# A change to a kernel

A Trainium2 kernel in raw Bass. Each change is traced through the code before it is run; then its result is given, and at the end why.

## The inputs

From the reference program:

~~~python
D_MODEL = 1024
BATCH = 1
SEQ = 512
DEPTH = 1
RET_HEADS = 4
RET_DK = 64
RET_DV = 128
RET_CHUNK = 128
NSA_HEADS = 8
NSA_GROUPS = 2
NSA_HPG = NSA_HEADS // NSA_GROUPS
NSA_DH = 64
CMP_LEN = 32
CMP_STRIDE = 16
CMP_HIDDEN = 128
SLC_LEN = 64
SLC_TOPK = 16
WIN = 512
NSA_QB = 64
D_FF = ((8 * D_MODEL + 3 * 256 - 1) // (3 * 256)) * 256
ROPE_THETA = 10000.0
EPS = 1e-6
NEG = -1e30
FORCE = 1e6
IN_SIZES = (RET_HEADS * RET_DK, RET_HEADS * RET_DK, RET_HEADS * RET_DV, RET_HEADS * RET_DV,
            NSA_HEADS * NSA_DH,
            NSA_GROUPS * NSA_DH, NSA_GROUPS * NSA_DH,
            NSA_GROUPS * NSA_DH, NSA_GROUPS * NSA_DH,
            NSA_GROUPS * NSA_DH, NSA_GROUPS * NSA_DH,
            3 * NSA_HEADS)
IN_COLS = sum(IN_SIZES)
IN_SPLITS = tuple(int(v) for v in np.cumsum(IN_SIZES)[:-1])
MIX_WIDTH = RET_HEADS * RET_DV + NSA_HEADS * NSA_DH
kernel_name = 'hybrid_retention_nsa_block'
_drawn_inputs = setup_inputs
def setup_inputs(seed: int = 0) -> dict:
    key = jax.random.key(seed)
    k = jax.random.split(key, 20)
    def nrm(kk, shape, s):
        return jax.random.normal(kk, shape, jnp.float32) * s
    L, D, DH = DEPTH, D_MODEL, NSA_DH
    return {
        'x': nrm(k[0], (BATCH, SEQ, D), 1.0),
        'c': nrm(k[1], (BATCH, D), 1.0),
        'ln_mix_g': 1.0 + nrm(k[2], (L, D), 0.02),
        'ln_ffn_g': 1.0 + nrm(k[3], (L, D), 0.02),
        'w_ada': nrm(k[4], (L, D, 6 * D), 0.5 * D ** -0.5),
        'b_ada': nrm(k[5], (L, 6 * D), 0.01),
        'w_in': nrm(k[6], (L, D, IN_COLS), D ** -0.5),
        'cmp_pe_k': nrm(k[7], (L, CMP_LEN, DH), 0.02),
        'cmp_w1_k': nrm(k[8], (L, CMP_LEN * DH, CMP_HIDDEN), (CMP_LEN * DH) ** -0.5),
        'cmp_w2_k': nrm(k[9], (L, CMP_HIDDEN, DH), CMP_HIDDEN ** -0.5),
        'cmp_pe_v': nrm(k[10], (L, CMP_LEN, DH), 0.02),
        'cmp_w1_v': nrm(k[11], (L, CMP_LEN * DH, CMP_HIDDEN), (CMP_LEN * DH) ** -0.5),
        'cmp_w2_v': nrm(k[12], (L, CMP_HIDDEN, DH), CMP_HIDDEN ** -0.5),
        'w_out': nrm(k[13], (L, MIX_WIDTH, D), MIX_WIDTH ** -0.5),
        'w_ff_gate': nrm(k[14], (L, D, D_FF), D ** -0.5),
        'w_ff_up': nrm(k[15], (L, D, D_FF), D ** -0.5),
        'w_ff_down': nrm(k[16], (L, D_FF, D), D_FF ** -0.5),
        'ln_final_g': 1.0 + nrm(k[17], (D,), 0.02),
    }
def setup_inputs(seed=0):
    import zlib
    import numpy as np
    out = dict(_drawn_inputs(seed))
    spreads = {}
    factors = {'ln_mix_g': 8.0,
     'ln_ffn_g': 8.0,
     'b_ada': 5.059,
     'cmp_pe_k': 8.0,
     'cmp_w1_k': 4.308,
     'cmp_w2_k': 4.128,
     'cmp_pe_v': 51.091,
     'ln_final_g': 8.009}
    for name, (base, spread) in spreads.items():
        noise = np.random.default_rng([zlib.crc32(name.encode()), seed]).standard_normal(out[name].shape)
        drawn = base * np.exp(spread * noise) if base else spread * noise
        out[name] = jnp.asarray(drawn.astype(out[name].dtype))
    for name, factor in factors.items():
        out[name] = (out[name] * factor).astype(out[name].dtype)
    return out
~~~

## The kernel

This version passes the check below. Parts that the changes do not touch are left out, as marked.

~~~python
from contextlib import ExitStack
import numpy as np
import concourse.bass as bass
from concourse import mybir
F32 = mybir.dt.float32
F32R = mybir.dt.float32r
ALU = mybir.AluOpType
ACT = mybir.ActivationFunctionType
AX = mybir.AxisListType
P = 128
T, D, DFF = 512, 1024, 2816
TT, KT, FT = T // P, D // P, DFF // P
RH, RDK, RDV = 4, 64, 128
NH, NG, HPG, DH = 8, 2, 4, 64
CL, CS, CHID = 32, 16, 128
NC = T // CS - CL // CS + 1
CP = 32
EPS = 1e-6
BIG = 1e30
QSCALE = -(DH ** -0.5)
C_CMP = 2048
C_Q = 1536
C_WIN = 2560
# ... lines 24 to 31 stand in the diff
U0_OUT = U_IN
U0_GU = U0_OUT + U_OUT
U0_DOWN = U0_GU + U_GU
# ... lines 35 to 41 stand in the diff
EARLY = 8
ADA = [1, 0, 2, 4, 3, 5]
ADA_START = 16
# ... lines 45 to 51 stand in the diff
        items += [("early", 4 * q + j) for j in range(4)] + [("w", q)]
    a = ADA_START
# ... lines 54 to 63 stand in the diff
    return items
def block_kernel(nc, x, c, ln_mix_g, ln_ffn_g, w_ada, b_ada, w_in, cmp_pe_k, cmp_w1_k, cmp_w2_k,
                 cmp_pe_v, cmp_w1_v, cmp_w2_v, w_out, w_ff_gate, w_ff_up, w_ff_down, ln_final_g,
# ... lines 67 to 77 left out
    def ada_ops(j):
        return 8 * (j // 2 + 1) - (j + 1) % 2 if j < ADA_START else ADA_OPS + j - ADA_START + 1
    with ExitStack() as ctx:
        KB = 1024
        BASE = 16512
        def at(name, shape, dt, kb):
            return nc.alloc_sbuf_tensor_at(name, shape, dt, offset=BASE + int(kb * KB))
        small_at = [112 * KB + 4128]
        def small(name, shape, dt=F32):
            kb = small_at[0] / KB
            small_at[0] += (4 * int(np.prod(shape[1:])) + 31) // 32 * 32
            return at(name, shape, dt, kb)
# ... lines 90 to 100 left out
        cst = at("cst", [P, K_N], F32, 112)
        R = 122
# ... lines 103 to 107 left out
        QTh = at("QTh", [P, HPG, T], F32R, R)
        QTl = at("QTl", [P, HPG, T], F32R, R + 8)
        KTh = at("KTh", [P, 2, T], F32R, R + 16)
        KTl = at("KTl", [P, 2, T], F32R, R + 20)
# ... lines 112 to 116 left out
        rg = at("rg", [P, TT, RH * RDV], F32, R + 44)
        stage = at("stage", [P, TT, 512], F32, R + 54)
        rot = at("rot", [P, TT, 512], F32, R + 62)
        rt = at("rt", [P, 2, 512], F32, R + 70)
        flat = at("flat", [P, CL * DH], F32, R + 74)
        Pr = at("Pr", [P, 3, T], F32, R + 54)
# ... lines 123 to 128 stand in the diff
        pcT = at("pcT", [P, NG, P], F32, 106)
        tmpo = at("tmpo", [P, T], F32, 107)
        sqj = at("sqj", [P, T], F32, 109)
        wxh = at("wxh", [P, OUT_TAIL, D], F32R, R + 16)
# ... lines 133 to 137 left out
        xb = at("xb", [P, 2, D], F32, R + 76)
        sg = at("sg", [P, 2, T], F32, R + 76)
        h2 = at("h2", [P, 2, 4, P], F32, 108)
        BD = small("BD", [P, NG, HPG * DH])
# ... lines 142 to 149 stand in the diff
        mods = small("mods", [P, 4, KT])
        ones = at("ones", [P, P], F32, R + 52)
        ssq = small("ssq", [P, TT])
        ssq2 = small("ssq2", [P, TT])
# ... lines 154 to 157 left out
        gates = small("gates", [P, TT, 3 * NH])
# ... lines 159 to 164 left out
        ident = cst[:, K_ID:K_ID + P]
        rope = cst[:, K_ROPE:K_ROPE + TT * P].rearrange("p (t n) -> p t n", t=TT)
        cmask = cst[:, K_CMASK:K_CMASK + TT * CP].rearrange("p (t n) -> p t n", t=TT)
        ps = ctx.enter_context(nc.psum_tensor("ps", [P, 8, 512], F32))
        kv_dram = nc.dram_tensor("kv_scratch", (T, 2 * P), F32, kind="Internal").ap()
        def sem(name):
            return ctx.enter_context(nc.semaphore(name))
        raw_in = [sem(f"raw_in{i}") for i in range(RAW)]
        early_in = [sem(f"early_in{i}") for i in range(EARLY)]
        rows_in, biases_in, ident_in, const_in, w1_in, w2_in = sem("rows_in"), sem("biases_in"), sem("ident_in"), sem("const_in"), sem("w1_in"), sem("w2_in")
        bias1_in, bias2_in = sem("bias1_in"), sem("bias2_in")
        gfin_in, decay_in, flat_in = sem("gfin_in"), sem("decay_in"), sem("flat_in")
        x_in = [sem(f"x_in{t}") for t in range(TT)]
        xagain_in, kv_out = sem("xagain_in"), sem("kv_out")
        out_done = [sem(f"out_done{t}") for t in range(TT)]
        w_hi, w_lo, unit_used, ada_used = sem("w_hi"), sem("w_lo"), sem("unit_used"), sem("ada_used")
        ones_set, rowsT, cols_ok, c_silu, mod_sum, mod_read = (sem(n) for n in ("ones_set", "rowsT", "cols_ok", "c_silu", "mod_sum", "mod_read"))
        w_scaled = sem("w_scaled")
        h2b_ok, sqv_done = sem("h2b_ok"), sem("sqv_done")
        h_full = sem("h_full")
        sq_done, xn_done, xT_ps, xT_ok, h_hi, h_lo = (sem(n) for n in ("sq_done", "xn_done", "xT_ps", "xT_ok", "h_hi", "h_lo"))
# ... lines 186 to 191 stand in the diff
        cs_ps, c_pre, c_exp, c_den, c_T, cT_ok, c_o = (sem(n) for n in ("cs_ps", "c_pre", "c_exp", "c_den", "c_T", "cT_ok", "c_o"))
        y_sum, r_s, r_dec, r_y, r_sq, r_norm = (sem(n) for n in ("y_sum", "r_s", "r_dec", "r_y", "r_sq", "r_norm"))
        mixT_ps, mix_hi, mix_lo = (sem(n) for n in ("mixT_ps", "mix_hi", "mix_lo"))
# ... lines 195 to 200 stand in the diff
        def unit(u):
            if u < U0_OUT:
                c0, n = CHUNKS[u // UPC]
                k = 2 * (u % UPC)
# ... lines 205 to 209 left out
            if u < U0_DOWN:
                f, up = divmod(u - U0_GU, 2)
                w = w_ff_up if up else w_ff_gate
                return (w[:, f * P:(f + 1) * P].rearrange("(k p) n -> p k n", p=P),
                        lambda s: s.rearrange("p (k n) -> p k n", k=KT))
# ... lines 215 to 223 stand in the diff
                return wxh[:, k, 0:n], wxl[:, k, 0:n]
            return wh[:, u % SPLIT, 0:n], wl[:, u % SPLIT, 0:n]
        def size(u):
            return 2 * CHUNKS[u // UPC][1] if u < U0_OUT else D
        @block.sync
        def _(sp):
            def refill(n):
                if n >= RAW:
                    kind, j = ring[n - RAW]
                    if kind == "w":
                        sp.wait_ge(w_lo, j + 1)
                    else:
                        sp.wait_ge(ada_used, ada_ops(j))
                kind, j = ring[n]
                slot = n % RAW
                if kind == "w":
                    src, view = unit(j)
                    sp.dma_start(view(raw[:, slot, :]), src).then_inc(raw_in[slot], 16)
# ... lines 242 to 280 left out
        def _(pool):
# ... lines 282 to 305 left out
            for u in range(UNITS):
# ... lines 307 to 314 left out
                if u == 18:
                    pool.wait_ge(mlp1, 1)
                    pool.dma_start(ga2[:, :], b_ada[5 * D:6 * D].partition_broadcast(P)).then_inc(bias2_in, 16)
# ... lines 318 to 321 left out
        def _(a):
# ... lines 323 to 326 left out
                a.wait_ge(act_step, steps[0])
            def wait_used(u):
# ... lines 329 to 337 stand in the diff
                else:
                    a.wait_ge(a_used, u - U0_DOWN + 1)
            def high(u):
                slot, count = place[("w", u)]
                n = size(u)
                a.wait_ge(raw_in[slot], count)
                if U0_GU <= u < U0_GU + SPLIT:
                    wait_used(u - SPLIT - OUT_TAIL)
                elif u >= U0_GU or SPLIT <= u < U0_OUT + SPLIT:
                    wait_used(u - SPLIT)
                if U0_OUT <= u < U0_GU or u >= U0_DOWN:
                    a.wait_ge(w_scaled, u - U0_OUT + 1 if u < U0_GU else U_OUT + u - U0_DOWN + 1)
                a.activation(split(u, n)[0], raw[:, slot, 0:n], ACT.Copy).then_inc(w_hi, 1)
            a.dma_start(cst[:, 0:P], consts[:, 0:P]).then_inc(ident_in, 16)
            a.wait_ge(ones_set, 1)
            for dst, src in ((0, c), (8, ln_mix_g), (16, ln_ffn_g)):
                v = src.rearrange("(r n) -> r n", n=P)
                a.dma_start(rows[dst:dst + v.shape[0], :], v).then_inc(rows_in, 16)
# ... lines 356 to 366 left out
            a.activation(identR[:, :], ident, ACT.Copy).then_inc(consts_r, 1)
            a.wait_ge(const_in, 16)
            a.activation(maskR[:, :], cst[:, K_MASK:K_MASK + P], ACT.Copy).then_inc(consts_r, 1)
            high(0)
            for k in range(KT):
                a.wait_ge(xT_ps, k + 1)
                a.activation(xT[:, k, :], ps[:, k % 4, :], ACT.Copy).then_inc(xT_ok, 1)
            for k in range(KT):
                if k % 2 and k < KT - 1:
                    high(k // 2 + 1)
                a.wait_ge(mod_read, k // 2 + 1)
# ... lines 378 to 380 left out
                a.activation(hf[:, k % 2, :], xT[:, k, :], ACT.Identity, bias=mods[:, 1, k:k + 1],
                             scale=mods[:, 0, k:k + 1]).then_inc(h_full, 1)
                a.wait_ge(h_full, k + 1)
# ... lines 384 to 410 stand in the diff
                    if ch == K_CMP:
                        a.wait_ge(proj_ev, t + 1)
                        a.dma_start(kv_dram[t * P:(t + 1) * P, :], stage[:, t, 0:2 * P]).then_inc(kv_out, 16)
            def load_blocks():
                a.wait_ge(kv_out, 16 * TT)
                a.wait_ge(flat_zero, 1)
                for kv in range(2):
                    for g in range(NG):
                        row = (kv * NG + g) * CP
                        col = (kv * NG + g) * DH
                        src = kv_dram[0:NC * CS, col:col + DH].rearrange("(c l) d -> c l d", l=CS)
                        nxt = kv_dram[CS:(NC + 1) * CS, col:col + DH].rearrange("(c l) d -> c l d", l=CS)
                        dst = flat[row:row + NC, :].rearrange("c (h l d) -> c h l d", h=2, d=DH)
                        a.dma_start(dst[:, 0], src).then_inc(flat_in, 16)
                        a.dma_start(dst[:, 1], nxt).then_inc(flat_in, 16)
# ... lines 426 to 439 stand in the diff
                ins.then_inc(rot_hi, 1)
            for v in range(U_PROJ):
                if v and v % UPC == 0:
                    evacuate(v // UPC - 1)
                if v:
# ... lines 445 to 460 stand in the diff
                b, hd = divmod(n % 16, 8)
                head = hd % NG * HPG + hd // NG
# ... lines 463 to 465 left out
                a.activation(Pr[:, n % 3, 0:w], ps[:, s_bank(n), 0:w], ACT.Exp, bias=mn[:, n % 8:n % 8 + 1], scale=-1.0,
                             accum_out=den[:, i % 2, b, head:head + 1]).then_inc(p_exp, 1)
            def pT_copy(n):
# ... lines 469 to 472 left out
                a.activation(PT[:, n % 2, 0:w], ps[:, 2, 0:w], ACT.Copy).then_inc(pT_ok, 1)
            def mix_high(i):
                a.wait_ge(mixT_ps, i + 1)
                a.activation(hTh[:, :, i * P:(i + 1) * P], ps[:, 6:8, :].rearrange("p b (k q) -> p (b k) q", k=4),
                             ACT.Copy).then_inc(mix_hi, 1)
            def ret_squares(i):
                a.wait_ge(r_y, RH * (i + 1))
                for h in range(RH):
                    ins = a.activation(sqj[:, h * P:(h + 1) * P], ps[:, 7, h * P:(h + 1) * P], ACT.Square,
                                       accum_out=yss[:, h:h + 1])
# ... lines 483 to 494 stand in the diff
                    ret_squares(i - 1)
                if i >= 1 and s == mix_step(i) + 1:
                    mix_high(i - 1)
                if s == 9 and i < TT:
                    a.wait_ge(c_pre, i + 1)
                    a.activation(pc[:, :, :], sc[:, :, :], ACT.Exp, scale=-1.0).then_inc(c_exp, 1)
                if s == 10 and i < TT:
                    a.wait_ge(c_T, i + 1)
                    a.activation(pcT[:, :, :], ps[:, 6, 0:2 * P].rearrange("p (g q) -> p g q", g=NG), ACT.Copy).then_inc(cT_ok, 1)
            a.wait_ge(pv, 16 * TT)
            a.wait_ge(r_norm, TT)
# ... lines 506 to 553 left out
        def _(v_):
# ... lines 555 to 560 left out
            def ada_early(q, ops):
                for o in ops:
# ... lines 563 to 565 left out
                    dst = acc[:, i, 2 * q * P:2 * (q + 1) * P]
                    src = early[:, j % EARLY, 2 * kk * P:2 * (kk + 1) * P]
# ... lines 568 to 572 left out
            def ada(j):
                g, k = divmod(j, KT)
                slot, count = place[("ada", j)]
                if k == 0 and g in (3, 4):
                    d.wait_ge(mod_sum, {3: 4, 4: 6}[g])
                if k == 0 and g == 5:
                    d.wait_ge(mlp1, 1)
                d.wait_ge(raw_in[slot], count)
                dst = acc2[:, :] if g == 5 else acc[:, g % 2, :]
                if k == 0:
                    d.tensor_scalar(dst, raw[:, slot, :], cs[:, k:k + 1], None, ALU.mult).then_inc(ada_used, 1)
                else:
                    d.wait_ge(ada_used, ada_ops(j) - 1)
                    d.scalar_tensor_tensor(dst, raw[:, slot, :], cs[:, k:k + 1], dst, ALU.mult, ALU.add).then_inc(ada_used, 1)
            def mod_columns(n, i, c0, k0, k1, b_off, g_off):
                d.wait_ge(mod_sum, n)
                dst = mods[:, i, k0:k1]
                add = d.tensor_tensor(dst, ps[:, 7, c0:c0 + k1 - k0], cols[:, b_off + k0:b_off + k1], ALU.add)
                if g_off is None:
                    return add
                then(add)
                return d.tensor_tensor(dst, dst, cols[:, g_off + k0:g_off + k1], ALU.mult)
# ... lines 595 to 649 left out
            def rope_chunk(ch, tiles):
                for t in tiles:
                    if TT * ch + t:
                        d.wait_ge(roped, TT * ch + t)
                    d.wait_ge(proj_ev, TT * ch + t + 1)
                    if ch == K_CMP:
                        src = stage[:, t, 2 * P:3 * P].rearrange("p (h x) -> p h x", x=DH)
                        dst = rot[:, t, 0:P].rearrange("p (h x) -> p h x", x=DH)
                        rotate(src, rope[:, t, :], 2, dst).then_inc(roped, 1)
                    elif ch == K_Q:
                        if t == 0:
                            d.wait_ge(rotT, 1)
                        src = stage[:, t, :].rearrange("p (h x) -> p h x", x=DH)
# ... lines 663 to 676 stand in the diff
            def rot_low(n):
# ... lines 678 to 685 stand in the diff
                                                 QTh[:, :, t * P:(t + 1) * P].bitcast(F32), ALU.mult, ALU.subtract)
                ins.then_inc(rot_lo, 1)
            def flat_add(b):
                d.wait_ge(flatT_ps, b + 1)
                for kv in range(2):
                    src = ps[:, 6, :].rearrange("p (j n) -> p j n", j=4)[:, :, kv * 2 * CP:(kv + 1) * 2 * CP]
                    pe_ = cols[:, 56 + 16 * kv + 4 * b:60 + 16 * kv + 4 * b].unsqueeze(2).broadcast_to([P, 4, 2 * CP])
# ... lines 693 to 702 stand in the diff
                d.wait_ge(kc_rot, 1)
                d.wait_ge(ones_set, 3)
                for g in range(NG):
                    for h in range(HPG):
                        ins = d.tensor_copy(BD[CP * h:CP * (h + 1), g, h * DH:(h + 1) * DH],
                                            ps[0:CP, 6, P + g * DH:P + (g + 1) * DH])
# ... lines 709 to 715 stand in the diff
                if v == 8:
                    mod_rows(5, ga1, 0)
                if v == 10:
# ... lines 719 to 734 stand in the diff
                if n >= 8:
                    d.wait_ge(p_exp, n - 7)
# ... lines 737 to 739 left out
            def add_branch(i, b):
# ... lines 741 to 745 left out
                y = mix[:, i % 2, 512:1024]
                d.tensor_tensor(y, y, tmpo[:, :], ALU.add).then_inc(y_sum, 1)
                d.wait_ge(y_sum, 3 * i + b + 1)
# ... lines 749 to 760 stand in the diff
                then(d.tensor_tensor(mnc[:, :], mnc[:, :], gates[:, i, 0:NH], ALU.mult))
                if i == 0:
                    then(d.tensor_scalar(mnc[:, :], mnc[:, :], cst[:, K_VALID:K_VALID + 1], None, ALU.mult))
            def cmp_out(i):
# ... lines 765 to 767 left out
                d.tensor_tensor(heads_view(mix[:, i % 2, 512:1024]), heads_view(ps[:, 7, :]),
                                mnc[:, :].unsqueeze(2).broadcast_to([P, NH, DH]), ALU.mult).then_inc(y_sum, 1)
                d.wait_ge(y_sum, 3 * i + 1)
            def ret_decay(i, h):
# ... lines 772 to 777 left out
                d.tensor_tensor(ats[:, h % 2, 0:w], ps[:, 6, 0:w], decay[:, h, (TT - 1 - i) * P:TT * P], ALU.mult).then_inc(r_dec, 1)
            def ret_var(i):
                d.wait_ge(r_sq, i + 1)
                d.tensor_scalar(yss[:, :], yss[:, :], 1.0 / RDV, EPS, ALU.mult, ALU.add).then_inc(var_ok, 1)
            def ret_norm(i):
# ... lines 783 to 791 stand in the diff
                d.tensor_tensor(hTl[:, :, i * P:(i + 1) * P], ps[:, 6:8, :].rearrange("p b (k q) -> p (b k) q", k=4),
                                hTh[:, :, i * P:(i + 1) * P].bitcast(F32), ALU.subtract).then_inc(mix_lo, 1)
            for n in range(16 * TT + 7):
# ... lines 795 to 810 stand in the diff
                if i >= 1 and s == mix_step(i) + 1:
                    mix_low(i - 1)
# ... lines 813 to 822 left out
            def residual(t):
                d.wait_ge(d_ps, t + 1)
                d.wait_ge(xagain_in, 16 * TT)
                d.tensor_tensor(x1[:, t, :], ps[:, 2 * t:2 * t + 2, :].rearrange("p b n -> p (b n)"), x1[:, t, :], ALU.add).then_inc(x1_ok, 1)
                d.wait_ge(sq2, t + 1)
                d.tensor_scalar(rstd[:, t:t + 1], ssq[:, t:t + 1], 1.0 / D, EPS, ALU.mult, ALU.add).then_inc(var_ok, 1)
# ... lines 829 to 883 left out
        def _(pe):
            mm = pe.matmul
            def product(o, ah_, al_, bh_, bl_, first, last):
                mm(o, ah_, bh_, start=first, stop=False)
                mm(o, ah_, bl_, start=False, stop=False)
                return mm(o, al_, bh_, start=False, stop=last)
# ... lines 890 to 901 left out
            def sum_columns(i, c0, ks):
                for n, k in enumerate(ks):
                    ins = mm(ps[:, 7, c0 + n:c0 + n + 1], acc[:, i, k * P:(k + 1) * P], ones[:, 0:1], start=True, stop=True)
                return ins
            def sum_rows(g, half, bank=7):
                pe.wait_ge(ada_used, ada_ops(KT * (g + 1) - 1))
                src = acc2 if g == 5 else acc[:, g % 2, :]
                mm(ps[:, bank, :], ones[:, :], src[:, half * 512:(half + 1) * 512], start=True, stop=True).then_inc(mod_sum, 1)
            def modulation(q):
                pe.wait_ge(ada_used, 16 * (q + 1))
                if q:
                    pe.wait_ge(mod_read, q)
                sum_columns(0, 4 * q, (2 * q, 2 * q + 1))
                sum_columns(1, 4 * q + 2, (2 * q, 2 * q + 1)).then_inc(mod_sum, 1)
            pe.wait_ge(ones_set, 2)
            modulation(0)
            def flat_transposes(b):
# ... lines 919 to 922 left out
                for j in range(4):
                    ins = pe.transpose(ps[:, 6, j * P:(j + 1) * P], flat[:, (4 * b + j) * P:(4 * b + j + 1) * P], ident)
                ins.then_inc(flatT_ps, 1)
# ... lines 926 to 939 stand in the diff
            for v in range(U_PROJ):
                ch, q = divmod(v, UPC)
                n = CHUNKS[ch][1]
                pe.wait_ge(w_lo, v + 1)
                bh, bl = (w.rearrange("p (k n) -> p k n", k=2) for w in split(v, 2 * n))
                for t in range(TT):
                    if v < UPC - 1 and t == TT // 2:
                        modulation(q + 1)
                    if ch and q == 0:
                        pe.wait_ge(proj_ev, TT * (ch - 1) + t + 1)
                    for kk in range(2):
# ... lines 951 to 953 left out
                        tok = slice(t * P, (t + 1) * P)
                        ins = product(ps[:, t, 0:n], hTh[:, k, tok], hTl[:, k, tok], bh[:, kk, :], bl[:, kk, :], k == 0, k == KT - 1)
# ... lines 956 to 962 stand in the diff
                if v == 7:
                    pe.wait_ge(mod_read, 4)
                    sum_rows(2, 0)
                if v == 9:
                    pe.wait_ge(mod_read, 5)
                    sum_rows(2, 1)
                if v == 13:
                    pe.wait_ge(flatT_ok, 4)
                    pe.wait_ge(w1_in, 32)
                    pe.wait_ge(mod_read, 6)
# ... lines 973 to 977 left out
                if v == 14:
                    pe.wait_ge(mlp1_silu, 1)
                    pe.wait_ge(w2_in, 32)
                    for kv in range(2):
                        for g in range(NG):
# ... lines 983 to 1008 stand in the diff
                product(o, QTh[g0:g1, h, qs], QTl[g0:g1, h, qs], KTh[g0:g1, b, 0:w], KTl[g0:g1, b, 0:w], True, False)
                mm(ps[:, s_bank(n), i * P:w], identR[:, :], maskR[:, :], start=False, stop=True).then_inc(s_ps, 1)
            def transposes(n):
                i = n // 16
                pe.wait_ge(p_exp, n + 1)
# ... lines 1014 to 1030 left out
            def cmp_scores(i):
                if i == 0:
                    pe.wait_ge(kcT_lo, 1)
                    pe.wait_ge(mod_read, 8)
# ... lines 1035 to 1045 stand in the diff
                if h == 0:
                    pe.wait_ge(cT_ok, i + 1)
                if RH * i + h:
# ... lines 1049 to 1053 left out
            def ret_values(i, h):
                pe.wait_ge(r_dec, RH * i + h + 1)
                pe.wait_ge(proj_ev, TT * K_RV + (1 if i == 0 else TT))
                if h == 0:
                    pe.wait_ge(y_sum, 3 * i + 1)
                for j in range(i + 1):
                    ins = mm(ps[:, 7, h * P:(h + 1) * P], ats[:, h % 2, j * P:(j + 1) * P], rv[:, j, h * P:(h + 1) * P],
# ... lines 1061 to 1087 stand in the diff
                    scores(n)
                if 3 <= n <= 16 * TT + 2:
# ... lines 1090 to 1101 stand in the diff
                    mix_transposes(i - 1)
                if s == 8 and i < TT:
# ... lines 1104 to 1199 left out
def shape_constants():
# ... lines 1201 to 1212 left out
    end = np.arange(CP) * CS + CL - 1
    seen = (end[None, :] <= np.arange(T)[:, None]) & (np.arange(CP) < NC)[None, :]
# ... lines 1215 to 1220 stand in the diff
    diff = (TT - 1 - x[None, :] // P) * P + x[None, :] % P - q[:, None]
    dec = np.where(diff[None] >= 0, np.exp(log_g[:, None, None] * np.maximum(diff, 0)[None]), 0.0)
# ... lines 1223 to 1245 left out
~~~

## The check

Each version is built for the chip and then run in the instruction-level simulator with its race detector on. The run must end, and the outputs must be finite and agree with the reference within bounds. A version can fail by a data race, a semaphore race, a deadlock, NaN or inf, wrong values, a read of memory that it has not written, or a refusal by the build. The simulator fills memory that was never written with NaN and refuses most reads of bytes that still belong to an earlier tile.

## Change 1, to the kernel above

~~~diff
--- before.py
+++ after.py
@@ -24,8 +24,8 @@
 C_RQK = 0
 C_RV = 512
 C_RG = 1024
-CHUNKS = [(C_CMP, 512), (C_Q, 512), (C_WIN, 280), (C_RQK, 512), (C_RG, 512), (C_RV, 512)]
-K_CMP, K_Q, K_WIN, K_RQK, K_RG, K_RV = range(6)
+CHUNKS = [(C_CMP, 512), (C_Q, 512), (C_RQK, 512), (C_WIN, 280), (C_RV, 512), (C_RG, 512)]
+K_CMP, K_Q, K_RQK, K_WIN, K_RV, K_RG = range(6)
 UPC = 4
 U_PROJ = UPC * K_RV
 U_IN, U_OUT, U_GU, U_DOWN = UPC * len(CHUNKS), KT, 2 * FT, FT
@@ -35,7 +35,9 @@
 UNITS = U0_DOWN + U_DOWN
 OUT_TAIL = KT // 2
 DOWN_TAIL = 3
-RV_STEPS = 16
+LATE_STEPS = 2 * TT * UPC
+THREE = 36
+assert THREE % 6 == 0 and THREE > LATE_STEPS
 OUT_STEPS = (39, 41, 43, 51)
 SPLIT = 4
 RAW = 7
@@ -45,7 +47,8 @@
 ADA_LATE = 5 * KT
 ADA_OPS = 4 * ADA_START
 K_ID, K_MASK, K_ROPE, K_CMASK, K_VALID, K_CROPE = 0, 128, 256, 768, 896, 900
-K_N = 1028
+K_GROUP = 1028
+K_N = 1030
 def stream():
     items = []
     for q in range(UPC):
@@ -54,10 +57,10 @@
     for u in range(3, UNITS):
         if u > 3:
             items.append(("w", u))
-        if u <= U_PROJ:
-            upto = ADA_START - (-(ADA_LATE - ADA_START) * (u - 2) // (U_PROJ - 2))
+        if u <= U_PROJ + 2:
+            upto = ADA_START - (-(ADA_LATE - ADA_START) * (u - 2) // U_PROJ)
         else:
-            upto = min(KT * len(ADA), a + 2)
+            upto = KT * len(ADA)
         while a < upto:
             items.append(("ada", a))
             a += 1
@@ -123,6 +126,8 @@
         PT = at("PT", [P, 2, T], F32, R + 60)
         mix = at("mix", [P, 2, D], F32, R + 64)
         ats = at("ats", [P, 2, T], F32, R + 72)
+        stage_w = at("stage_w", [P, TT, P], F32, R + 74)
+        rot_w = at("rot_w", [P, TT, P], F32, R + 44)
         decay = at("decay", [P, RH, T], F32, R + 76)
         sc = at("sc", [P, NH, CP], F32, 104)
         pc = at("pc", [P, NH, CP], F32, 105)
@@ -142,8 +147,8 @@
         w2 = small("w2", [P, 2, DH])
         identR = small("identR", [P, P], F32R)
         maskR = small("maskR", [P, P], F32R)
-        KCh = small("KCh", [P, CP], F32R)
-        KCl = small("KCl", [P, CP], F32R)
+        KCh = small("KCh", [P, NG, CP], F32R)
+        KCl = small("KCl", [P, NG, CP], F32R)
         rows = at("rows", [P, P], F32, 108)
         cols = small("cols", [P, 88])
         cs = small("cs", [P, KT])
@@ -186,6 +191,7 @@
         proj_ev, roped, rotT, rot_hi, rot_lo = (sem(n) for n in ("proj_ev", "roped", "rotT", "rot_hi", "rot_lo"))
         flat_zero, flatT_ps, flatT_ok, mlp1, mlp1_silu, mlp2, kc_rot, bd_ok, kcT, kcT_hi, kcT_lo = (
             sem(n) for n in ("flat_zero", "flatT_ps", "flatT_ok", "mlp1", "mlp1_silu", "mlp2", "kc_rot", "bd_ok", "kcT", "kcT_hi", "kcT_lo"))
+        late_ps, rg_ok = sem("late_ps"), sem("rg_ok")
         consts_r, var_ok, rstd_ok = sem("consts_r"), sem("var_ok"), sem("rstd_ok")
         N_X, N_RET, N_X1, N_X2 = 1, 2, 2 + TT, 2 + 2 * TT
         s_ps, s_min, p_exp, p_T, pT_ok, pv = (sem(n) for n in ("s_ps", "s_min", "p_exp", "p_T", "pT_ok", "pv"))
@@ -195,6 +201,7 @@
         o_ps, x1_ok, sq2, xb_ok, xbT, h2_ok, h2_hi, h2_lo = (sem(n) for n in ("o_ps", "x1_ok", "sq2", "xb_ok", "xbT", "h2_ok", "h2_hi", "h2_lo"))
         gate_ps, up_ps, sg_ok, act_ok, a_hi, a_lo, a_used = (sem(n) for n in ("gate_ps", "up_ps", "sg_ok", "act_ok", "a_hi", "a_lo", "a_used"))
         d_ps, x2_ok, sq3, y_ok = (sem(n) for n in ("d_ps", "x2_ok", "sq3", "y_ok"))
+        gates_ok = sem("gates_ok")
         y_ps, y_scaled = sem("y_ps"), sem("y_scaled")
         dve_step, act_step = sem("dve_step"), sem("act_step")
         block = ctx.enter_context(nc.Block())
@@ -215,9 +222,9 @@
             f = u - U0_DOWN
             return w_ff_down[f * P:(f + 1) * P, :], lambda s: s
         def mix_step(i):
-            return 6 if i == 1 else 5
+            return 5 if i == TT - 1 else 6
         def s_bank(n):
-            return n % 2 if n < RV_STEPS + 2 else (0, 1, 3)[n % 3]
+            return n % 2 if n < THREE else (0, 1, 3)[n % 3]
         def split(u, n):
             if U0_OUT + KT - OUT_TAIL <= u < U0_GU:
                 k = u - U0_OUT - KT + OUT_TAIL
@@ -329,9 +336,10 @@
                 if u < U_PROJ:
                     a.wait_ge(unit_used, u + 1)
                 elif u < U0_OUT:
-                    a.wait_ge(o_ps, (TT - 1) * K_RV + TT)
+                    c_, q = divmod(u - U_PROJ, UPC)
+                    a.wait_ge(late_ps, TT * UPC * c_ + (TT - 1) * UPC + q + 1)
                 elif u < U0_GU:
-                    a.wait_ge(unit_used, u + 1 - UPC)
+                    a.wait_ge(unit_used, u + 1 - (U_IN - U_PROJ))
                 elif u < U0_DOWN:
                     f, up = divmod(u - U0_GU, 2)
                     a.wait_ge(up_ps if up else gate_ps, f + 1)
@@ -384,27 +392,28 @@
                 a.activation(hTh[:, k, :], hf[:, k % 2, :], ACT.Copy).then_inc(h_hi, 1)
             def evacuate(ch, tiles=range(TT)):
                 for t in tiles:
-                    if ch == K_RV or t < TT - 1:
+                    if ch >= K_RV:
+                        a.wait_ge(late_ps, (TT * (ch - K_RV) + t + 1) * UPC)
+                    elif t < TT - 1:
                         a.wait_ge(o_ps, (TT - 1) * ch + t + 1)
                     else:
                         a.wait_ge(unit_used, UPC * (ch + 1))
+                    if K_CMP < ch < K_RV:
+                        a.wait_ge(roped, TT * (ch - 1) + t + 1)
                     if ch == K_CMP:
                         a.activation(stage[:, t, 0:384], ps[:, t, 0:384], ACT.Copy)
                         ins = a.activation(V[:, t, 0, :], ps[:, t, 384:512], ACT.Copy)
                     elif ch == K_Q:
-                        a.wait_ge(roped, t + 1)
                         a.wait_ge(kv_out, 16 * TT)
                         ins = a.activation(stage[:, t, :], ps[:, t, :], ACT.Copy)
                     elif ch == K_WIN:
-                        a.wait_ge(roped, TT + t + 1)
-                        a.activation(stage[:, t, 0:P], ps[:, t, 0:P], ACT.Copy)
+                        a.activation(stage_w[:, t, :], ps[:, t, 0:P], ACT.Copy)
                         a.activation(V[:, t, 1, :], ps[:, t, P:2 * P], ACT.Copy)
                         ins = a.activation(gates[:, t, :], ps[:, t, 2 * P:2 * P + 3 * NH], ACT.Tanh, scale=0.5)
                     elif ch == K_RQK:
-                        a.wait_ge(roped, 2 * TT + t + 1)
                         ins = a.activation(stage[:, t, :], ps[:, t, :], ACT.Copy)
                     elif ch == K_RG:
-                        ins = a.activation(rg[:, t, :], ps[:, t, :], ACT.Silu)
+                        ins = a.activation(rg[:, t, :], ps[:, 3, :], ACT.Tanh, scale=0.5)
                     else:
                         ins = a.activation(rv[:, t, :], ps[:, 3, :], ACT.Copy)
                     ins.then_inc(proj_ev, 1)
@@ -426,14 +435,14 @@
             def rot_high(n):
                 a.wait_ge(rotT, n + 1)
                 src = ps[:, 4 + n % 2, :]
-                if n == 0 or n == 5:
-                    ins = a.activation(KTh[:, n // 5, :], src, ACT.Copy)
+                if n == 0 or n == 9:
+                    ins = a.activation(KTh[:, n // 9, :], src, ACT.Copy)
                 elif n < 5:
                     t = n - 1
                     ins = a.activation(QTh[:, :, t * P:(t + 1) * P], src.rearrange("p (h q) -> p h q", h=HPG),
                                        ACT.Copy, scale=QSCALE)
                 else:
-                    t = n - 6
+                    t = n - 5
                     v = src.rearrange("p (h q) -> p h q", h=4)
                     a.activation(rqT[:, :, t * P:(t + 1) * P], v[:, 0:2], ACT.Copy)
                     ins = a.activation(rkT[:, :, t * P:(t + 1) * P], v[:, 2:4], ACT.Copy, scale=RDK ** -0.5)
@@ -445,16 +454,15 @@
                     high(v + 3)
                 if v == 5:
                     load_blocks()
-                for n in {7: [0], 10: [1, 2], 12: [3, 4], 15: [5], 18: [6, 7], 19: [8, 9]}.get(v, []):
+                for n in {7: [0], 10: [1, 2], 12: [3, 4], 14: [5, 6]}.get(v, []):
                     rot_high(n)
                 if v == 14:
                     a.wait_ge(mlp1, 1)
                     a.activation(hs[:, :, :], ps[:, 7, 0:4 * CP].rearrange("p (i n) -> p i n", i=2), ACT.Silu).then_inc(mlp1_silu, 1)
-                if v == 18:
-                    a.wait_ge(kcT, 1)
-                    a.activation(KCh[:, :], ps[:, 7, 0:CP], ACT.Copy).then_inc(kcT_hi, 1)
-            evacuate(K_RG)
+            evacuate(K_WIN)
             high(U_PROJ + 3)
+            rot_high(7)
+            rot_high(8)
             def exp(n):
                 i = n // 16
                 w = (i + 1) * P
@@ -483,12 +491,22 @@
                 ins.then_inc(r_sq, 1)
             for n in range(16 * TT + 7):
                 i, s = divmod(n, 16)
-                if n % 4 == 0 and 4 <= n <= RV_STEPS:
-                    evacuate(K_RV, [n // 4 - 1])
+                if n % UPC == 0 and UPC <= n <= LATE_STEPS:
+                    ch, t = divmod(n // UPC - 1, TT)
+                    evacuate(K_RV + ch, [t])
                 if 1 <= n <= 16 * TT:
                     exp(n - 1)
                 if 3 <= n <= 16 * TT + 2:
                     pT_copy(n - 3)
+                if n == 2:
+                    a.wait_ge(kcT, 1)
+                    for g in range(NG):
+                        ins = a.activation(KCh[:, g, :], ps[:, 7, 0:CP], ACT.Copy, scale=cst[:, K_GROUP + g:K_GROUP + g + 1])
+                    ins.then_inc(kcT_hi, 1)
+                if n == 4:
+                    rot_high(9)
+                if 14 <= n < 14 + UPC:
+                    high(U_PROJ + UPC + n - 14)
                 if n - 1 in OUT_STEPS:
                     high(U0_OUT + OUT_STEPS.index(n - 1))
                 if s == 1 and i >= 1:
@@ -663,14 +681,12 @@
                         dst = rot[:, t, :].rearrange("p (h g x) -> p g h x", g=NG, x=DH)
                         rotate(src, rope[:, t, :], NH, dst, lambda z: z.rearrange("p (g h) x -> p g h x", g=NG)).then_inc(roped, 1)
                     elif ch == K_WIN:
-                        if t == 0:
-                            d.wait_ge(rotT, 5)
-                        src = stage[:, t, 0:P].rearrange("p (h x) -> p h x", x=DH)
-                        dst = rot[:, t, 0:P].rearrange("p (h x) -> p h x", x=DH)
+                        src = stage_w[:, t, :].rearrange("p (h x) -> p h x", x=DH)
+                        dst = rot_w[:, t, :].rearrange("p (h x) -> p h x", x=DH)
                         rotate(src, rope[:, t, :], 2, dst).then_inc(roped, 1)
                     else:
                         if t == 0:
-                            d.wait_ge(rotT, 6)
+                            d.wait_ge(rotT, 5)
                         src = stage[:, t, :].rearrange("p (h x) -> p h x", x=DH)
                         dst = rot[:, t, :].rearrange("p (h x) -> p h x", x=DH)
                         rotate(src, rope[:, t, :], NH, dst).then_inc(roped, 1)
@@ -678,8 +694,8 @@
                 d.wait_ge(rotT, n + 1)
                 d.wait_ge(rot_hi, n + 1)
                 src = ps[:, 4 + n % 2, :]
-                if n == 0 or n == 5:
-                    ins = d.tensor_tensor(KTl[:, n // 5, :], src, KTh[:, n // 5, :].bitcast(F32), ALU.subtract)
+                if n == 0 or n == 9:
+                    ins = d.tensor_tensor(KTl[:, n // 9, :], src, KTh[:, n // 9, :].bitcast(F32), ALU.subtract)
                 else:
                     t = n - 1
                     ins = d.scalar_tensor_tensor(QTl[:, :, t * P:(t + 1) * P], src.rearrange("p (h q) -> p h q", h=HPG), QSCALE,
@@ -693,10 +709,8 @@
                     ins = d.tensor_tensor(flatT[:, 4 * b:4 * b + 4, kv * 2 * CP:(kv + 1) * 2 * CP], src, pe_, ALU.add)
                 ins.then_inc(flatT_ok, 1)
             def compressed():
-                d.wait_ge(proj_ev, TT * 3)
-                d.tensor_scalar(gates[:, :, :], gates[:, :, :], 0.5, 0.5, ALU.mult, ALU.add)
                 d.wait_ge(mlp2, 1)
-                d.wait_ge(roped, TT * K_WIN + 2)
+                d.wait_ge(roped, TT * (K_RQK + 1))
                 kc = ps[0:CP, 6, 0:P].rearrange("p (g x) -> p g x", g=NG)
                 rotate(kc, cst[0:CP, K_CROPE:K_CROPE + P], NG, kcr[:, :].rearrange("p (g x) -> p g x", g=NG),
                        parts=CP).then_inc(kc_rot, 1)
@@ -709,7 +723,7 @@
                 ins.then_inc(bd_ok, 1)
             d.wait_ge(const_in, 16)
             for v in range(U_PROJ):
-                for n in {7: [0], 10: [1, 2], 12: [3, 4], 15: [5]}.get(v, []):
+                for n in {7: [0], 10: [1, 2], 12: [3, 4]}.get(v, []):
                     rot_low(n)
                 if 9 <= v <= 12:
                     flat_add(v - 9)
@@ -719,16 +733,12 @@
                     mod_rows(6, ga1, 1)
                 if v == 15:
                     compressed()
-                if v == 16:
+                if v == 15:
                     mod_columns(7, 2, 32, 0, KT, 48, 16).then_inc(mod_read, 1)
-                if v == 18:
-                    d.wait_ge(kcT_hi, 1)
-                    d.tensor_tensor(KCl[:, :], ps[:, 7, 0:CP], KCh[:, :].bitcast(F32), ALU.subtract).then_inc(kcT_lo, 1)
-                if 4 <= v and v // UPC - 1 <= K_RQK and v % UPC < 2:
+                if 4 <= v and v % UPC < 2:
                     rope_chunk(v // UPC - 1, (0, 1) if v % UPC == 0 else (2, 3))
                 for j in ada_after.get(v + 3, []):
                     ada(j)
-            mod_columns(8, 3, 40, 0, KT, 40, None).then_inc(mod_read, 1)
             def row_min(n):
                 w = (n // 16 + 1) * P
                 d.wait_ge(s_ps, n + 1)
@@ -749,12 +759,14 @@
             def cmp_scores(i):
                 d.wait_ge(cs_ps, i + 1)
                 for g in range(NG):
-                    ins = d.tensor_tensor(sc[:, g * HPG:(g + 1) * HPG, :], ps[:, 6 + g, 0:P].rearrange("p (h n) -> p h n", h=HPG),
+                    ins = d.tensor_tensor(sc[:, g * HPG:(g + 1) * HPG, :],
+                                          ps[:, 6, 0:2 * P].rearrange("p (h g n) -> p g h n", h=HPG, g=NG)[:, g],
                                           cmask[:, i, :].unsqueeze(1).broadcast_to([P, HPG, CP]), ALU.add)
                 then(ins)
                 then(d.tensor_reduce(mnc[:, :], sc[:, :, :], AX.X, ALU.min))
                 d.tensor_tensor(sc[:, :, :], sc[:, :, :], mnc[:, :].unsqueeze(2).broadcast_to([P, NH, CP]), ALU.subtract).then_inc(c_pre, 1)
             def cmp_gates(i):
+                d.wait_ge(gates_ok, 1)
                 d.wait_ge(c_exp, i + 1)
                 then(d.tensor_reduce(mnc[:, :], pc[:, :, :], AX.X, ALU.add))
                 then(d.reciprocal(mnc[:, :], mnc[:, :]))
@@ -783,9 +795,8 @@
                 d.wait_ge(rstd_ok, N_RET + i)
                 then(d.tensor_tensor(heads_view(tmpo[:, :], RH), heads_view(ps[:, 7, :], RH),
                                      yss[:, :].unsqueeze(2).broadcast_to([P, RH, RDV]), ALU.mult))
-                if i == 0:
-                    d.wait_ge(proj_ev, TT * (K_RG + 1))
-                d.tensor_tensor(mix[:, i % 2, 0:512], tmpo[:, :], rg[:, i, :], ALU.mult).then_inc(r_norm, 1)
+                d.wait_ge(rg_ok, i + 1)
+                d.scalar_tensor_tensor(mix[:, i % 2, 0:512], tmpo[:, :], 0.5, rg[:, i, :], ALU.mult, ALU.mult).then_inc(r_norm, 1)
                 d.wait_ge(r_norm, i + 1)
             def mix_low(i):
                 d.wait_ge(mix_hi, i + 1)
@@ -795,16 +806,34 @@
                 i, s = divmod(n, 16)
                 if n < 16 * TT:
                     row_min(n)
-                if 2 <= n < 2 + KT:
-                    ada(ADA_LATE + n - 2)
-                if n == RV_STEPS + 4:
+                if n < 2:
+                    rope_chunk(K_WIN, (2 * n, 2 * n + 1))
+                if n == 2:
+                    d.wait_ge(proj_ev, TT * K_RV)
+                    d.tensor_scalar(gates[:, :, :], gates[:, :, :], 0.5, 0.5, ALU.mult, ALU.add).then_inc(gates_ok, 1)
+                    d.wait_ge(kcT_hi, 1)
+                    for g in range(NG):
+                        ins = d.scalar_tensor_tensor(KCl[:, g, :], ps[:, 7, 0:CP], cst[:, K_GROUP + g:K_GROUP + g + 1],
+                                                     KCh[:, g, :].bitcast(F32), ALU.mult, ALU.subtract)
+                    ins.then_inc(kcT_lo, 1)
+                if n == 4:
+                    rot_low(9)
+                if n == 5:
+                    mod_columns(8, 3, 40, 0, KT, 40, None).then_inc(mod_read, 1)
+                if 3 <= n < 3 + KT:
+                    ada(ADA_LATE + n - 3)
+                if UPC * (TT + 1) <= n <= LATE_STEPS and n % UPC == 0:
+                    t = n // UPC - TT - 1
+                    d.wait_ge(proj_ev, TT * K_RG + t + 1)
+                    d.scalar_tensor_tensor(rg[:, t, :], rg[:, t, :], 1.0, ps[:, 3, :], ALU.add, ALU.mult).then_inc(rg_ok, 1)
+                if n == 2 * 16 + 4:
                     mod_rows(9, ga2, 0)
                     mod_rows(10, ga2, 1, bank=6)
                 if n in OUT_STEPS:
                     scale_unit(U0_OUT + OUT_STEPS.index(n))
                 if s == 1 and i >= 1:
                     ret_var(i - 1)
-                if s == 2 and i >= 1:
+                if i >= 1 and s == (5 if i == 1 else 2):
                     ret_norm(i - 1)
                 if s == 4 and i >= 1:
                     add_branch(i - 1, 2)
@@ -926,14 +955,15 @@
             def rot_transposes(n):
                 if n >= 2:
                     pe.wait_ge(rot_hi, n - 1)
-                    pe.wait_ge(rot_lo, min(n - 1, 6))
-                if n == 0 or n == 5:
-                    pe.wait_ge(roped, TT if n == 0 else 3 * TT)
+                    pe.wait_ge(rot_lo, min(n - 1, 5))
+                if n == 0 or n == 9:
+                    pe.wait_ge(roped, TT if n == 0 else 4 * TT)
                     for t in range(TT):
-                        ins = pe.transpose(ps[:, 4 + n % 2, t * P:(t + 1) * P], rot[:, t, 0:P], ident)
+                        src = rot[:, t, 0:P] if n == 0 else rot_w[:, t, :]
+                        ins = pe.transpose(ps[:, 4 + n % 2, t * P:(t + 1) * P], src, ident)
                 else:
-                    t = n - 1 if n < 5 else n - 6
-                    pe.wait_ge(roped, (TT if n < 5 else 3 * TT) + t + 1)
+                    t = (n - 1) % 4
+                    pe.wait_ge(roped, (TT if n < 5 else 2 * TT) + t + 1)
                     for h in range(4):
                         ins = pe.transpose(ps[:, 4 + n % 2, h * P:(h + 1) * P], rot[:, t, h * P:(h + 1) * P], ident)
                 ins.then_inc(rotT, 1)
@@ -956,7 +986,7 @@
                     if q == UPC - 1 and t < TT - 1:
                         ins.then_inc(o_ps, 1)
                 ins.then_inc(unit_used, 1)
-                for m in {6: [0], 9: [1, 2], 11: [3, 4], 14: [5], 17: [6, 7], 18: [8, 9]}.get(v, []):
+                for m in {6: [0], 9: [1, 2], 11: [3, 4], 13: [5, 6], 15: [7, 8]}.get(v, []):
                     rot_transposes(m)
                 if 8 <= v <= 11:
                     flat_transposes(v - 8)
@@ -983,26 +1013,24 @@
                             ins = mm(ps[0:CP, 6, kv * P + g * DH:kv * P + (g + 1) * DH], hs[:, kv, g * CP:(g + 1) * CP], w2[:, kv, :],
                                      start=True, stop=True)
                     ins.then_inc(mlp2, 1)
-                if v == 15:
                     pe.wait_ge(ada_used, ada_ops(4 * KT - 1))
                     sum_columns(1, 32, range(KT)).then_inc(mod_sum, 1)
-                if v == 17:
+                if v == 15:
                     pe.wait_ge(kc_rot, 1)
                     pe.wait_ge(mod_read, 7)
                     pe.transpose(ps[:, 7, 0:CP], kcr[:, :], ident[0:CP, 0:CP]).then_inc(kcT, 1)
-                if v == U_PROJ - 1:
-                    pe.wait_ge(kcT_lo, 1)
-                    pe.wait_ge(ada_used, ada_ops(5 * KT - 1))
-                    sum_columns(0, 40, range(KT)).then_inc(mod_sum, 1)
             def scores(n):
                 i = n // 16
                 b, hd = divmod(n % 16, 8)
                 h, g = divmod(hd, 2)
                 w = (i + 1) * P
-                if n == RV_STEPS + 4:
-                    pe.wait_ge(proj_ev, TT * (K_RV + 1))
+                if n == THREE + 2:
+                    pe.wait_ge(rg_ok, TT)
                 elif n >= 2:
-                    pe.wait_ge(p_exp, n - 1 if n < RV_STEPS + 4 else n - 2)
+                    pe.wait_ge(p_exp, n - 1 if n < THREE + 2 else n - 2)
+                if n == 8:
+                    pe.wait_ge(rot_hi, 10)
+                    pe.wait_ge(rot_lo, 6)
                 g0, g1 = g * DH, (g + 1) * DH
                 qs = slice(i * P, (i + 1) * P)
                 o = ps[:, s_bank(n), 0:w]
@@ -1035,11 +1063,9 @@
                 else:
                     pe.wait_ge(mix_lo, i)
                 qs = slice(i * P, (i + 1) * P)
-                for g in range(NG):
-                    g0, g1 = g * DH, (g + 1) * DH
-                    for h in range(HPG):
-                        ins = product(ps[:, 6 + g, h * CP:(h + 1) * CP], QTh[g0:g1, h, qs], QTl[g0:g1, h, qs],
-                                      KCh[g0:g1, :], KCl[g0:g1, :], True, True)
+                for h in range(HPG):
+                    ins = product(ps[:, 6, h * NG * CP:(h + 1) * NG * CP], QTh[:, h, qs], QTl[:, h, qs],
+                                  KCh[:, :, :].rearrange("p g n -> p (g n)"), KCl[:, :, :].rearrange("p g n -> p (g n)"), True, True)
                 ins.then_inc(cs_ps, 1)
             def ret_scores(i, h):
                 p0 = (h % 2) * RDK
@@ -1061,27 +1087,30 @@
                              start=j == 0, stop=j == i)
                 ins.then_inc(r_y, 1)
             def mix_transposes(i):
-                if i == 0:
+                if i == 1:
                     pe.wait_ge(mod_read, 10)
                 pe.wait_ge(y_sum, 3 * (i + 1))
                 pe.wait_ge(r_norm, i + 1)
                 for k in range(KT):
                     ins = pe.transpose(ps[:, 6 + k // 4, (k % 4) * P:(k % 4 + 1) * P], mix[:, i % 2, k * P:(k + 1) * P], ident)
                 ins.then_inc(mixT_ps, 1)
-            def rv_piece(t, q):
+            def late_piece(c_, t, q):
+                u = U_PROJ + UPC * c_ + q
                 if t == 0:
-                    pe.wait_ge(w_lo, U_PROJ + q + 1)
-                elif q == 0:
-                    pe.wait_ge(proj_ev, TT * K_RV + t)
-                bh, bl = (w.rearrange("p (k n) -> p k n", k=2) for w in split(U_PROJ + q, D))
+                    pe.wait_ge(w_lo, u + 1)
+                if q == 0 and c_ + t:
+                    if c_ and t:
+                        pe.wait_ge(rg_ok, t)
+                    else:
+                        pe.wait_ge(proj_ev, TT * K_RV + TT * c_ + t)
+                bh, bl = (w.rearrange("p (k n) -> p k n", k=2) for w in split(u, D))
                 tok = slice(t * P, (t + 1) * P)
                 for kk in range(2):
                     k = 2 * q + kk
                     ins = product(ps[:, 3, :], hTh[:, k, tok], hTl[:, k, tok], bh[:, kk, :], bl[:, kk, :], k == 0, k == KT - 1)
-                if q == UPC - 1:
-                    ins.then_inc(o_ps, 1)
+                ins.then_inc(late_ps, 1)
             pe.wait_ge(proj_ev, TT * K_RV)
-            pe.wait_ge(rot_hi, 10)
+            pe.wait_ge(rot_hi, 9)
             for n in range(16 * TT + 4):
                 i, s = divmod(n, 16)
                 if n < 16 * TT:
@@ -1090,12 +1119,18 @@
                     transposes(n - 3)
                 if n >= 4:
                     values(n - 4)
-                if n < RV_STEPS:
-                    rv_piece(*divmod(n, UPC))
+                if n < LATE_STEPS:
+                    late_piece(n // UPC // TT, n // UPC % TT, n % UPC)
+                if n == 3:
+                    rot_transposes(9)
+                if n == 4:
+                    pe.wait_ge(kcT_lo, 1)
+                    pe.wait_ge(ada_used, ada_ops(5 * KT - 1))
+                    sum_columns(0, 40, range(KT)).then_inc(mod_sum, 1)
                 if s == 0 and i >= 1:
                     ret_values(i - 1, RH - 1)
-                if n == RV_STEPS + 4:
-                    pe.wait_ge(r_norm, 1)
+                if n == 2 * 16 + 4:
+                    pe.wait_ge(r_norm, 2)
                     sum_rows(5, 0)
                     sum_rows(5, 1, bank=6)
                 if i >= 1 and s == mix_step(i):
@@ -1215,6 +1250,8 @@
     m = np.where(seen, 0.0, BIG).astype(np.float32)
     k[:, K_CMASK:K_CMASK + TT * CP] = m.reshape(TT, P, CP).transpose(1, 0, 2).reshape(P, TT * CP)
     k[:, K_VALID] = (q >= CL - 1)
+    for g in range(NG):
+        k[:, K_GROUP + g] = (q // DH == g)
     k[0:CP, K_CROPE:K_CROPE + P] = rope_rows(end)
     log_g = np.log(1.0 - 2.0 ** (-5.0 - np.arange(RH)))
     x = np.arange(T)
~~~

### Trace

1. Hunks in order.
 - Chunk order becomes CMP, Q, RQK, WIN, RV, RG, so `U_PROJ` goes from 20 to 16. RV and RG become late pieces over 32 steps; `THREE` is 36.
 - `K_GROUP` adds two constant columns. `stream()` paces 24 ada items over 16 units.
 - `stage_w` (R+74), `rot_w` (R+44) and a two-group KCh/KCl are new. Semaphores `late_ps`, `rg_ok` and `gates_ok` are new.
 - `mix_step` changes, `s_bank` switches at 36, and `wait_used` has new counts.
 - ACT: `evacuate`, `rot_high` indices, KCh at n=2, `rot_high(9)` at n=4, `high` at n=14..17.
 - DVE: rope of WIN at n=0,1; gates and KCl at n=2; `rot_low(9)`; late ada; rg product; `ret_norm(0)` at s=5.
 - PE: rot transposes moved, kcT at v=15, `sum_columns` moved, compressed scores in bank 6 only, `late_piece`.

2. `cst` has 1030 floats, 4120 bytes, and smalls begin 4128 bytes after its start, so it fits. KCh and KCl grow 128 bytes each. Several smalls are left out, so the total cannot be formed.

3. Does the ada stream still deliver in time? With 24 items, `upto` is 16+ceil(1.5(u-2)): 18 at u=3, 33 at u=13, 40 at u=18. DVE runs `ada_after.get(v + 3, [])`, so u=13 is served at v=10 and u=18 at v=15. PE at v=14 needs items through 31 (count 80), met at DVE v=10. At n=4 it needs `ada_ops(39)` = 88, met at v=15. The last eight follow u=19 and are consumed at n=3..10.

4. Rotation chain. PE v=13 issues transposes 5 and 6. Number 6 asks `rot_hi` 5, `rot_lo` 5 and `roped` 10. ACT and DVE reach five at v=12, and RQK rope (v=12,13) waits `rotT` 5, issued at PE v=11. Transposes 7 and 8 need `rot_hi` 6 and 7, from ACT v=14. Bank 4 or 5 is released each time by the read of index n-2. Number 9 at PE n=3 asks `rot_hi` 8, `rot_lo` 5, `roped` 16; DVE n=0,1 supplies the last. `scores(8)` asks `rot_hi` 10 and `rot_lo` 6 before K of branch 1 is read.

5. Could `rot_w` collide with `rg[:, 0, :]`, both at R+44? PE reads `rot_w` at n=3. ACT writes `rg[:, 0, :]` at n=20 after `late_ps` 20, whose increments come from PE matmuls issued after that read; the Trainium skill states that matmuls finish in program order on TensorE. `stage_w` covers the first 2 KiB of `flat`, last transposed at v=8, and ACT writes it after `o_ps` 10 or more, in unit 15. Its second alias, `ats[:, 1, :]`, is written later by DVE, the engine that reads `stage_w`, after its `rot_low(9)` has waited for `rotT` 10, which PE raises behind `roped` 16. What else sat at R+44 earlier is in left-out lines.

6. Compressed keys. PE v=14 waits `mlp1_silu` before `sum_columns` reuses bank 7. v=15 waits `kc_rot` and `mod_read` 7 before the kcT transpose. ACT n=2 reads bank 7 into KCh, DVE n=2 waits `kcT_hi` and writes KCl, and PE n=4 waits `kcT_lo` before writing bank 7. The K_GROUP scale zeroes the other group's 64 partitions, so the 128-row contraction gives each group's score; the column order (h, g, n) matches the rearrange in DVE `cmp_scores`. `gates_ok` comes at n=2, before `cmp_gates`.

7. Late pieces. n=3 raises `late_ps` to 4, and ACT n=4 evacuates RV tile 0. n=4 waits `proj_ev` 17; n=16 waits `proj_ev` 20 and `w_lo` 21, from `high(20)` at ACT n=14, which itself waits `late_ps` 13 (PE n=12). n=20 waits `rg_ok` 1, from DVE n=20 after `proj_ev` 21 from ACT n=20. The last piece is n=31; its product comes at n=32, and `scores(38)` waits `rg_ok` 4 before bank 3 becomes a score bank (n=38 gives n%3=2). This closes without a cycle.

8. rg arithmetic: tanh(x/2)+1 times x, times 0.5 in `ret_norm`, is silu(x). `ret_norm(0)` moved to n=21, after `rg_ok` 1 at n=20 on DVE.

9. `unit_used` for out units: unit 24 gives 24+1-8 = 17, the first count after the 16 projection units. Correct as far as printed.

10. `mix_step` is next. Before: `return 6 if i == 1 else 5`. After: `return 5 if i == TT - 1 else 6`. It is called with the loop's i, while the tile handled is i-1, so the last tile belongs to i=4. ACT and DVE loop over `range(16 * TT + 7)`, n up to 70, where divmod gives i=4, s=6. Both test `s == mix_step(i) + 1`.
 - i=1: step 6, call at s=7, n=23, tile 0.
 - i=2: s=7, n=39, tile 1.
 - i=3: step 5, s=6, n=54, tile 2.
 - i=4: `mix_step(4)` is 6 because 4 is not TT-1=3, so s must be 7, n=71. The last n is 70.

11. Is tile 3 then skipped? Before the change `mix_step(4)` was 5, so s=6 matched at n=70, exactly the last trip; that is what the +7 range reaches. After it, neither `mix_high(3)` nor `mix_low(3)` runs in these loops. A separate call in the left-out tail would have made a second call in the earlier version, so the printed lines give no support for one. PE's loop ends at n=67, so its last transpose was already issued elsewhere, in left-out lines.

12. Consequence: `mix_hi` and `mix_lo` stop at 3. The output projection must read tile 3 of `hTh`/`hTl`, and a correct earlier version likely waits for the fourth `mix_lo` before it. That wait line is left out, but its count of 4 can no longer be met. PE would stop there, and ACT and DVE would then wait on its output. Without such a wait, tile 3 would still hold the layer's h and give finite wrong values.

13. Ranking: every other traced place closes. The skipped last mix tile is certain on every schedule. The expected form is a hang on `mix_lo` after the attention loop, with wrong values as the lesser alternative.

Verdict before the run: it deadlocks (chance of passing: 5 in 100).

### Result

The version deadlocked.

~~~text
DeadlockException: Deadlock detected!
simulate(): machine quiescent with 42 timeline(s) still parked — deadlock:
  core 0 I-1497: parked on SemWait { wait: SyncWait { sync_type: semaphore, id: 138, ant_name: Some("unit_used"), wait_mode: sem_ge_imm, wait_value: Some(17), wait_reg: None }, receive_overhead_ns: 8 }
  core 0 I-2875: parked on SemWait { wait: SyncWait { sync_type: semaphore, id: 214, ant_name: Some("d_ps"), wait_mode: sem_ge_imm, wait_value: Some(1), wait_reg: None }, receive_overhead_ns: 11 }
  core 0 I-304: parked on SemWait { wait: SyncWait { sync_type: semaphore, id: 137, ant_name: Some("w_lo"), wait_mode: sem_ge_imm, wait_value: Some(33), wait_reg: None }, receive_overhead_ns: 0 }
  core 0 I-5140: parked on SemWait { wait: SyncWait { sync_type: semaphore, id: 198, ant_name: Some("mix_lo"), wait_mode: sem_ge_imm, wait_value: Some(4), wait_reg: None }, receive_overhead_ns: 29 }
[cut]
~~~

## Trying a fix

Steps 10 to 12 found it: `mix_lo` 4 is the count whose fourth increment they show missing. `unit_used` 17 fits `wait_used(24)`, `w_lo` 33 follows unit 32, and `d_ps` 1 is `residual(0)`; all likely wait behind PE. The message is cut. A repair must give `mix_step(4)` 5.

~~~diff
--- before.py
+++ after.py
@@ -223,5 +223,5 @@
             return w_ff_down[f * P:(f + 1) * P, :], lambda s: s
         def mix_step(i):
-            return 5 if i == TT - 1 else 6
+            return 5 if i >= TT - 1 else 6
         def s_bank(n):
             return n % 2 if n < THREE else (0, 1, 3)[n % 3]
~~~

With `i` 4 the step is 5 again, so `mix_high(3)` and `mix_low(3)` match at n=70, the last trip, and `mix_lo` reaches 4. Steps for `i` 1 to 3 stay as the run already passed them. No count or space changes. The risk is a second fault in the output projection or later, which the hang hid, such as a stale count in left-out lines or wrong values. Chance of passing: 80 in 100.

The patched version passed the check.

The pass confirms that the fourth `mix_lo` comes and that no second fault shows; the patched version was not run on a chip. The patch cures the fault, changes only `i` 4 and gives up no part of the change. "A repair must give `mix_step(4)` 5" is too strong: `range(16 * TT + 8)` on ACT and DVE would likewise reach the match. The placing behind PE guesses at left-out lines, as its "likely" says.

## Why change 1 failed

A match in a step schedule must fall inside the trips of the loop that tests it, unless the call for that index is made elsewhere, as PE's last transpose must be. The rule comes from the printed loop code and both runs bear it out. Before the change, the `else 5` branch covered the drain trip. A chip would hang too: the wait has no remaining producer, and the Trainium skill's page on debugging hangs lists unsatisfiable semaphore waits as a cause (not run).

The trace in hindsight. The trace's verdict was right, and steps 10 and 11 decided it.

One clause of step 5 is too wide: at PE n = 3 `late_piece` stands before `rot_transposes(9)`, so the first four of the twenty `late_ps` increments come from matmuls issued before that read. The twentieth comes after it, so the step's conclusion holds.

Step 12 inferred a wait on a left-out line; the message settles it against the wrong-values alternative. The count in step 9 appears there as a parked wait, a consequence rather than an error. The pass bears out step 11's remark on PE's last transpose, since `mix_high(3)` waits for `mixT_ps` 4; the call itself stands in left-out lines. The patched version passed, so the hang hid no second fault that the check finds.

To carry over. When a step-schedule function is rewritten, evaluate it at every index the loops pass, including the drain trips after the last tile, and check that each matching step lies inside the loop's range or that the call for that index is made elsewhere. Otherwise a step that never matches drops its call, and with it any increment that a later wait counts on.
